# A change to a kernel

A Trainium2 kernel in raw Bass. Each change is traced through the code before it is run; then its result is given, and at the end why.

## The inputs

From the reference program:

~~~python
D_MODEL = 1024
BATCH = 1
SEQ = 512
DEPTH = 1
GRID_W = 64
CTX_LEN = 256
GLA_HEADS = 4
GLA_DK = 64
GLA_DV = 128
GLA_WIDTH = GLA_HEADS * GLA_DV
GATE_RANK = 16
GATE_NORMALIZER = 16.0
CHUNK = 64
POOL_WINDOWS = (2, 4, 8, 16)
POOL_GROUP = 128
POOL_WIDTH = POOL_GROUP * len(POOL_WINDOWS)
MIX_WIDTH = GLA_WIDTH + POOL_WIDTH
Q_COLS = GLA_HEADS * GLA_DK
K_COLS = GLA_HEADS * GLA_DK
V_COLS = GLA_WIDTH
G_COLS = GLA_WIDTH
A_COLS = 2 * GATE_RANK
P_COLS = POOL_WIDTH
OFF_K = Q_COLS
OFF_V = OFF_K + K_COLS
OFF_G = OFF_V + V_COLS
OFF_A = OFF_G + G_COLS
OFF_P = OFF_A + A_COLS
IN_COLS = OFF_P + P_COLS
N_GROUPS = 4
EXPERTS_PER_GROUP = 8
N_EXPERTS = N_GROUPS * EXPERTS_PER_GROUP
TOP_K_INNER = 2
D_EXPERT = 256
EPS = 1e-6
DEPTH_2 = 2
N_A_LAYERS = DEPTH_2 // 2
N_B_LAYERS = DEPTH_2 - N_A_LAYERS
GDN_HEADS = 8
GDN_DK = 128
GDN_DV = 128
GDN_KDIM = GDN_HEADS * GDN_DK
GDN_VDIM = GDN_HEADS * GDN_DV
QKV_DIM = 2 * GDN_KDIM + GDN_VDIM
CONV_WIDTH = 4
SB_HEADS = 8
def setup_inputs(seed=0):
    out = dict(first_inputs(seed))
    for name, value in second_inputs(seed + 1).items():
        if name != "x":
            out[name + "_2"] = value
    return out
def setup_inputs(seed=0):
    import zlib
    import numpy as np
    out = dict(_drawn_inputs(seed))
    spreads = {}
    factors = {'attn_norm_2': 5.377,
     'ffn_norm_2': 5.193,
     'gdn_o_gain_2': 8.0,
     'kv_norm_2': 23.134,
     'k_gain_2': 22.888,
     'sb_q_gain_2': 26.708}
    for name, (base, spread) in spreads.items():
        noise = np.random.default_rng([zlib.crc32(name.encode()), seed]).standard_normal(out[name].shape)
        drawn = base * np.exp(spread * noise) if base else spread * noise
        out[name] = __import__('jax').numpy.asarray(drawn.astype(out[name].dtype))
    for name, factor in factors.items():
        out[name] = (out[name] * factor).astype(out[name].dtype)
    return out
~~~

## The kernel

This version passes the check below. Parts that the changes do not touch are left out, as marked.

~~~python
from contextlib import ExitStack
import numpy as np
import concourse.bass as bass
from concourse import mybir
F32 = mybir.dt.float32
U8 = mybir.dt.uint8
ALU = mybir.AluOpType
ACT = mybir.ActivationFunctionType
AX = mybir.AxisListType
P = 128
D = 1024
KT = D // P
# ... lines 13 to 25 left out
LEVELS = 6
# ... lines 27 to 39 left out
TABLES = Cols([("ident", P), ("ones", P), ("incl", P), ("strict", P), ("after", P),
               ("glaf", P), ("glab", P), ("level", P * (LEVELS + 1)), ("rank", 8), ("resetg", TA), ("resetd", T),
# ... lines 42 to 46 left out
def tables():
# ... lines 48 to 57 left out
    lv = t[:, TABLES["level"]].reshape(P, LEVELS + 1, P)
    for n in range(LEVELS + 1):
        s = 1 << n
        lv[:, n] = (j // (2 * s) == i // (2 * s)) & (j % (2 * s) < s) & (i % (2 * s) >= s)
    t[:, TABLES["level"]] = lv.reshape(P, -1)
# ... lines 63 to 74 left out
def program(nc, xT, ctxT, stream, small, params, heads8, wdec, table, outT):
    with ExitStack() as ctx:
# ... lines 77 to 116 left out
                    src = flat(stream[bass.ds(i * SLOTS + b, 1)].rearrange("a p n -> p a n"))
                sp.dma_start(ring[:, s, :], src).then_inc(block_in[s], 16)
            while issued[0] < SLOTS and issued[0] < upto_block:
                one(issued[0])
                issued[0] += 1
            turns = (upto_block - issued[0]) // SLOTS
            if turns > 1:
                with sp.Fori(0, turns) as i:
                    for j in range(SLOTS):
                        one(issued[0] + j, i)
                issued[0] += turns * SLOTS
            while issued[0] < upto_block:
                one(issued[0])
                issued[0] += 1
        def block_here(pe, b, later=None):
            v = 16 * (b // SLOTS + 1)
            pe.wait_ge(block_in[b % SLOTS], v if later is None else later * 16 + v)
            return ring[:, b % SLOTS, :]
        def dense_tile(pe, w, act, out):
# ... lines 136 to 141 stand in the diff
        x_in = sem("x_in")
        hctx = sb("hctx", [P, KT, CTX])
        hand = ExitStack()
        cs = sb("cs", [P, 8, 2], on=hand)
        cs_ready = sem("cs_ready")
        mod_ready = sem("mod_ready")
        with nc.Block() as block:
            @block.scalar
            def _(act):
                act.dma_start(par[:, :], params).then_inc(small_in, 16)
                act.dma_start(sml[:, :], small).then_inc(small_in, 16)
                act.dma_start(tab[:, :], table).then_inc(small_in, 16)
                act.dma_start(ab8[:, :], heads8).then_inc(small_in, 16)
                act.dma_start(res[:, :, :], xT.rearrange("(k p) t -> p k t", p=P)).then_inc(x_in, 16)
                act.dma_start(hctx[:, :, :], ctxT.rearrange("(k p) t -> p k t", p=P)).then_inc(x_in, 16)
                act.wait_ge(small_in, 64)
                act.activation(cs[:, :, :], par[:, PARAMS["cvec"]].rearrange("p (k c) -> p k c", c=2),
                               ACT.Silu).then_inc(cs_ready, 1)
            @block.sync
            def _(sp):
                load_blocks(sp, STREAM["k"].start + SLOTS)
            @block.tensor
# ... lines 164 to 170 stand in the diff
                            m = pe.matmul(ps[:, 0, 2 * j:2 * j + 2], w[:, k * P:(k + 1) * P], cs[:, k, :],
                                          start=k == 0, stop=k == KT - 1)
                        m.then_inc(blocks_done, 1)
# ... lines 174 to 179 stand in the diff
                                     ps[:, 0, 0:16].rearrange("p (n c) -> p n c", c=2),
                                     par[:, bass.ds(i * 8, 8)].unsqueeze(2).to_broadcast([P, 8, 2]),
                                     ALU.add).then_inc(mod_ready, 1)
        hand.close()
        def norm(name, src, dst, gain, shift=None, n=T, first_wait=None):
            with ExitStack() as st:
                sq = sb(name + "_sq", [P, KT, n], on=st)
                rs = sb(name + "_rs", [P, n], on=st)
                squared, summed, root, scaled = (sem(name + s) for s in ("_squared", "_summed", "_root", "_scaled"))
                with nc.Block() as block:
                    @block.scalar
                    def _(act):
                        if first_wait:
                            act.wait_ge(*first_wait)
                        for k in range(KT):
                            act.activation(sq[:, k, :], src[:, k, :], ACT.Square).then_inc(squared, 1)
                        act.wait_ge(root, 1)
                        act.activation(rs[:, :], rs[:, :], ACT.Sqrt).then_inc(root, 1)
                        if shift is not None:
# ... lines 199 to 202 left out
                    def _(pe):
                        for k in range(KT):
                            pe.wait_ge(squared, k + 1)
                            m = pe.matmul(ps[:, 0, 0:n], ones, sq[:, k, :], start=k == 0, stop=k == KT - 1)
                        m.then_inc(summed, 1)
                    @block.vector
                    def _(ve):
                        ve.wait_ge(summed, 1)
# ... lines 211 to 214 left out
                        ve.wait_ge(squared, KT)
# ... lines 216 to 317 left out
        with nc.Block() as block:
# ... lines 319 to 351 left out
            def _(ve):
# ... lines 353 to 358 left out
                for dp in range(4):
                    pair, back = dp % 2, dp // 2
# ... lines 361 to 377 left out
                    for h in range(2):
                        r = slice(64 * h, 64 * h + 64)
                        step(ve.tensor_tensor(qbm[r, dp, h, :], qT[r, pair, :], e1[r, :], ALU.mult))
                    step(ve.tensor_tensor(kb[:, dp, :], kT[:, pair, 0:T], e2, ALU.mult))
                    step(ve.tensor_tensor(kst[:, dp, :], kT[:, pair, :], lg[:, :], ALU.mult))
# ... lines 383 to 386 left out
        with nc.Block() as block:
            @block.tensor
            def _(pe):
                for s in range(STEPS):
# ... lines 391 to 399 left out
                    for pair in range(2):
                        if s >= 2:
                            pe.wait_ge(ds_used, 8 * (s - 2) + 4 * pair + 4)
                        for d in range(2):
                            c = chunk_of(d, s)
                            m = pe.matmul(ps[:, 2 + u + 2 * pair, d * 256:d * 256 + 256],
                                          kstT[:, u, 2 * d + pair, c % 2, :],
                                          vtok[:, c // 2, pair * 256:pair * 256 + 256], start=True, stop=True)
# ... lines 408 to 421 left out
            def _(ve):
                for s in range(STEPS):
                    for pair in range(2):
                        ve.wait_ge(ds_done, 2 * s + pair + 1)
                        if s:
                            ve.wait_ge(ds_used, 8 * (s - 1) + 4 * pair + 4)
                        for d in range(2):
                            dp = 2 * d + pair
                            c = chunk_of(d, s)
                            for h in range(2):
                                r = slice(64 * h, 64 * h + 64)
                                o = d * 256 + h * P
                                ve.scalar_tensor_tensor(SS[r, dp, s + 1, :], SS[r, dp, s, :], tot[r, dp, c:c + 1],
                                                        ps[r, 2 + s % 2 + 2 * pair, o:o + P],
# ... lines 436 to 440 left out
        sc_zero, sc_done, sc_kept, o_done, o_kept = (sem(n) for n in ("sc_zero", "sc_done", "sc_kept", "o_done", "o_kept"))
        with nc.Block() as block:
# ... lines 443 to 446 left out
            def _(pe):
                for t in range(TT):
# ... lines 449 to 458 left out
                    if t >= 2:
                        pe.wait_ge(o_kept, t - 1)
# ... lines 461 to 474 left out
                    m.then_inc(o_done, 1)
            @block.vector
            def _(ve):
# ... lines 478 to 480 left out
                for t in range(TT):
                    if t >= 2:
                        ve.wait_ge(o_done, t - 1)
# ... lines 484 to 490 left out
            def _(act):
                for t in range(TT):
                    act.wait_ge(o_done, t + 1)
                    act.activation(oT[:, :, t * P:(t + 1) * P],
                                   ps[:, 4 + t % 2, :].rearrange("p (h i) -> p h i", h=4), ACT.Copy).then_inc(o_kept, 1)
# ... lines 496 to 671 left out
        silu_done, act_ready, out_done, acc_done, acc_zero = (
            sem(n) for n in ("silu_done", "act_ready", "out_done", "acc_done", "acc_zero"))
        with nc.Block() as block:
# ... lines 675 to 678 left out
            def _(pe):
                with pe.Fori(0, NEXP // 4) as i:
                    for u in range(4):
# ... lines 682 to 687 left out
                        for n in range(8):
                            t, half = n // 2, n % 2
                            pe.wait_ge(acc_done, e * 8 + n + 1)
# ... lines 691 to 701 left out
                        for f in range(2):
                            act.wait_ge(blocks_done, i * 24 + BE + 6 * u + 2 * f + 1)
                            act.wait_ge(act_ready, i * 8 + 2 * u + f + 1)
                            act.activation(sg[:, f, :], ps[:, 2 * f, :], ACT.Silu).then_inc(silu_done, 1)
            @block.vector
            def _(ve):
                ve.sem_inc(act_ready, 2)
                ve.sem_inc(acc_done, 4)
                ve.memset(acc, 0.0).then_inc(acc_zero, 1)
                ve.wait_ge(acc_zero, 1)
                with ve.Fori(0, NEXP // 4) as i:
                    for u in range(4):
                        for f in range(2):
                            ve.wait_ge(silu_done, i * 8 + 2 * u + f + 1)
                            ve.wait_ge(blocks_done, i * 24 + BE + 6 * u + 2 * f + 2)
                            ve.tensor_tensor(hid[:, f, :], sg[:, f, :], ps[:, 2 * f + 1, :], ALU.mult).then_inc(act_ready, 1)
                        for n in range(8):
                            t, half = n // 2, n % 2
                            if n < 7:
# ... lines 721 to 727 stand in the diff
        y_done, y_added = sem("y_done"), sem("y_added")
        with nc.Block() as block:
            @block.tensor
            def _(pe):
                for k in range(KT):
                    for t in range(TT):
                        m = pe.transpose(ps[:, k, t * P:(t + 1) * P],
                                         acc[:, t, k // 4, (k % 4) * P:(k % 4 + 1) * P], ident)
                    m.then_inc(y_done, 1)
            @block.vector
            def _(ve):
                for k in range(KT):
                    ve.wait_ge(y_done, k + 1)
                    ve.scalar_tensor_tensor(res[:, k, :], ps[:, k, :], mod[:, 40 + k, 0:1], res[:, k, :],
                                            ALU.mult, ALU.add).then_inc(y_added, 1)
        moe.close()
        norm("fin", res, res, lambda k: col("final", k))
        retire()
        norm("gn", res, hn, lambda k: col("attn", k))
# ... lines 747 to 799 left out
                step(ve.nop())
                ve.wait_ge(ab_act, 6)
                step(ve.tensor_tensor(rows[:, 2, :], rows[:, 1, :], rows[:, 3, :], ALU.mult))
                ve.wait_ge(ab_tr, 1)
                ve.tensor_copy(gcols[:, :, :, :].rearrange("p a t h -> p (a t h)"), ps[:, 2, 0:96]).then_inc(ab_cols, 1)
        st = gdn.enter_context(ExitStack())
        cin = sb("cin", [P, 2, 3, T + 3], on=st)
        cv = sb("cv", [P, 2, 3, T], on=st)
        sq = hctx[:, :, :].rearrange("p (u j b) t -> p u j (b t)", u=2, j=2)
        rs = sb("g_rs", [P, 2, 2, T], on=st)
        BG = STREAM["gdn"].start
        cin_zero = sem("cin_zero")
        (copied, gated_z, conv_step, conved, silued, squared, summed, mean_read, rooted, qk_step, qk_done) = (
            [sem(f"g_{n}{u}") for u in range(2)] for n in
            ("copied", "gated_z", "conv_step", "conved", "silued", "squared", "summed", "mean_read", "rooted",
             "qk_step", "qk_done"))
        with nc.Block() as block:
            @block.sync
            def _(sp):
# ... lines 819 to 824 stand in the diff
                with pe.Fori(0, HEADS // 2) as i:
# ... lines 826 to 840 stand in the diff
                with act.Fori(0, HEADS // 2) as i:
# ... lines 842 to 865 stand in the diff
                ve.wait_ge(cin_zero, 1)
# ... lines 867 to 896 stand in the diff
        st.close()
        def tiles(x):
            return x.rearrange("p (n i) -> p n i", n=TT)
        def every_tile(mask):
            return mask.unsqueeze(1).to_broadcast([P, TT, P])
        KD = sb("KD", [P, HEADS, T], on=gdn)
        AT = hn
        st = gdn.enter_context(ExitStack())
        rowm = hctx[:, :, :].rearrange("p (u a b) t -> p u a (b t)", u=2, a=2)
        dm, aT_, bmT, mm_, tn, tT = (sb(f"inv_{n}", [P, 2, T], on=st) for n in ("dm", "aT", "bmT", "m", "t", "tT"))
        ks = sb("ks", [P, 2, T], on=st)
        vs = sml[:, 0:2 * T].rearrange("p (u t) -> p u t", u=2)
        names = ("staged", "rowed", "spread", "diff", "expd", "exprow", "paired", "dve", "qdec", "t_tr", "kv_tr",
                 "t_copy", "kv_ready", "masked", "m_done", "m_copy", "xy_done", "updated", "fin_done", "fin_kept")
        S = {n: [sem(f"i_{n}{u}") for u in range(2)] for n in names}
        with nc.Block() as block:
            @block.scalar
            def _(act):
# ... lines 915 to 952 stand in the diff
            @block.vector
            def _(ve):
                with ve.Fori(0, HEADS // 2) as i:
                    heads = [bass.ds(i * 2 + u, 1) for u in range(2)]
                    def bycol(a, u):
                        return gcols[:, a, :, heads[u]].to_broadcast([P, TT, P])
                    for u in range(2):
                        for a in range(2):
# ... lines 961 to 982 stand in the diff
                            elif step == 3:
                                ins = ve.tensor_tensor(aT_[:, u, :], ps[:, 4 * u + 1, :], aT_[:, u, :], ALU.mult)
                            elif step == 4:
                                ins = ve.tensor_tensor(aT_[:, u, :], ps[:, 4 * u + 2, :], aT_[:, u, :], ALU.mult)
                            elif step == 5:
                                m0 = TABLES.at["level"][0]
                                ins = ve.tensor_tensor(t, at, every_tile(tab[:, m0:m0 + P]), ALU.mult)
# ... lines 990 to 1002 stand in the diff
                                         ).then_inc(S["kv_ready"][u], 1)
                        ve.tensor_tensor(tiles(ks[:, u, :]), ktok, bycol(2, u), ALU.mult).then_inc(S["kv_ready"][u], 1)
# ... lines 1005 to 1018 stand in the diff
            @block.tensor
            def _(pe):
                def four(out, lhsT, rhs):
                    for n in range(TT):
                        c = slice(n * P, (n + 1) * P)
                        m = pe.matmul(out[:, c], lhsT[:, c], rhs[:, c], start=True, stop=True)
                    return m
                with pe.Fori(0, HEADS // 2) as i:
# ... lines 1027 to 1040 stand in the diff
                            m = pe.matmul(B[u][3][:, n * P:(n + 1) * P], ks[:, u, n * P:(n + 1) * P], flat(q),
# ... lines 1042 to 1053 stand in the diff
                            m = pe.transpose(B[u][1][:, c], vs[:, u, c], ident)
# ... lines 1055 to 1072 stand in the diff
        retire()
        st = gdn.enter_context(ExitStack())
        St = sb("St", [P, HEADS, P], on=st)
        vn = sb("vn", [P, HEADS, P], on=st)
        s_zero, ws_done, vn_done, so_done, sd_done, o_kept2 = (
            [sem(f"{n}{g}") for g in range(2)] for n in ("s_zero", "ws_done", "vn_done", "so_done", "sd_done", "o_kept2"))
        s_next = [sem(f"s_next{g}") for g in range(2)]
        with nc.Block() as block:
            @block.tensor
            def _(pe):
                for n in range(TT):
                    c = slice(n * P, (n + 1) * P)
                    for g in range(2):
                        pe.wait_ge(s_next[g], 2 * n + 1)
                        for h in range(4):
                            m = pe.matmul(ps[:, g, h * P:(h + 1) * P], K[:, 4 * g + h, c], St[:, 4 * g + h, :],
                                          start=True, stop=True)
                        m.then_inc(ws_done[g], 1)
                    for g in range(2):
                        pe.wait_ge(vn_done[g], n + 1)
# ... lines 1093 to 1168 left out
        def feed_forward(layer):
            norm(f"fn{layer}", res, hn, lambda k: col("ffn", 8 * layer + k))
            with ExitStack() as st:
# ... lines 1172 to 1177 left out
                with nc.Block() as block:
# ... lines 1179 to 1212 left out
                    def _(ve):
                        ve.sem_inc(act_ready, 4)
# ... lines 1215 to 1238 left out
        def heads_normed(name, src, dst, gain, first_block):
            squared, summed, mean_read, rooted, step, done = (
                sem(f"{name}_{n}") for n in ("squared", "summed", "mean_read", "rooted", "step", "done"))
            with nc.Block() as block:
# ... lines 1243 to 1246 left out
                def _(pe):
                    for q in (0, 4):
# ... lines 1249 to 1252 left out
                        for h in range(q, q + 4):
                            pe.wait_ge(squared, h + 1)
                            if q:
                                pe.wait_ge(mean_read, h - 3)
                            pe.matmul(ps[:, 4 + h % 4, :], ones, sq[:, h, :], start=True, stop=True).then_inc(summed, 1)
                @block.scalar
                def _(act):
                    for q in (0, 4):
                        for h in range(q, q + 4):
                            act.wait_ge(blocks_done, first_block + h + 1)
                            act.activation(sq[:, h, :], ps[:, h % 4, :], ACT.Square).then_inc(squared, 1)
                        for h in range(q, q + 4):
                            act.wait_ge(mean_read, h + 1)
                            act.activation(rs[:, h, :], rs[:, h, :], ACT.Sqrt).then_inc(rooted, 1)
                @block.vector
                def _(ve):
                    for q in (0, 4):
                        for h in range(q, q + 4):
                            ve.wait_ge(summed, h + 1)
                            ve.tensor_scalar(rs[:, h, :], ps[:, 4 + h % 4, :], 1.0 / P, EPS, ALU.mult, ALU.add
                                             ).then_inc(mean_read, 1)
                        for h in range(q, q + 4):
                            ve.wait_ge(rooted, h + 1)
                            ve.reciprocal(rs[:, h, :], rs[:, h, :]).then_inc(step, 1)
                            ve.wait_ge(step, h + 1)
                            ve.wait_ge(squared, h + 1)
# ... lines 1279 to 1298 left out
                act.wait_ge(blocks_done, BV2 + KT)
                for n in range(8):
                    act.activation(mix[:, n, :], ps[:, n, :], ACT.Copy).then_inc(v_kept, 1)
        heads_normed("qh", hn, Q, col("qgain"), STREAM["sbq"].start)
        st.close()
        WIDTH = [T - a * P for a in range(TT)]
        OFF = [sum(WIDTH[:a]) for a in range(TT)]
        PACKED = sum(WIDTH)
        scale = float(P) ** -0.5
        st = sbt.enter_context(ExitStack())
        ks = sb("a_ks", [P, 2, T], on=st)
        vs = sb("a_vs", [P, 2, TT, P], on=st)
        lo, sp_, ln = (sb(f"a_{n}", [P, 2, PACKED], on=st) for n in ("lo", "sp", "ln"))
        names = ("staged", "z_done", "abs_done", "ln_done", "z_read", "summed", "fail_ready", "rest_done", "log_a",
                 "exp_done", "att_ready", "o_done", "o_kept")
        A = {n: [sem(f"a_{n}{u}") for u in range(2)] for n in names}
        with nc.Block() as block:
            @block.scalar
            def _(act):
# ... lines 1318 to 1355 stand in the diff
            @block.vector
# ... lines 1357 to 1377 stand in the diff
                                             ).then_inc(A["log_a"][u], 1)
            @block.tensor
            def _(pe):
# ... lines 1381 to 1394 stand in the diff
                                              tab[:, TABLES["after"]] if a == b else ones,
                                              sp_[:, u, OFF[b]:OFF[b] + WIDTH[b]], start=a == b, stop=a == b,
# ... lines 1397 to 1403 stand in the diff
                        m.then_inc(A["o_done"][u], 1)
        st.close()
        project_out("sbout", Q, STREAM["sbout"].start, None, STREAM["gu1"].start + SLOTS)
        sbt.close()
        feed_forward(1)
        stored = sem("stored")
        with nc.Block() as block:
            @block.sync
            def _(sp):
                sp.dma_start(outT.rearrange("(k p) t -> p k t", p=P), res[:, :, :]).then_inc(stored, 16)
                sp.wait_ge(stored, 16)
def kernel(**inputs):
    import concourse.bacc as bacc
    from concourse.bass_utils import run_bass_kernel_spmd
    a = {k: np.asarray(v) for k, v in inputs.items()}
    def by_tile(w):
        return w.reshape(KT, P, -1, P).transpose(2, 1, 0, 3).reshape(-1, P, 1024)
    def by_row(w):
        return w.reshape(-1, P, 1024)
# ... lines 1423 to 1463 left out
~~~

## The check

Each version is built for the chip and then run in the instruction-level simulator with its race detector on. The run must end, and the outputs must be finite and agree with the reference within bounds. A version can fail by a data race, a semaphore race, a deadlock, NaN or inf, wrong values, a read of memory that it has not written, or a refusal by the build. The simulator fills memory that was never written with NaN and refuses most reads of bytes that still belong to an earlier tile.

## Change 1, to the kernel above

~~~diff
--- before.py
+++ after.py
@@ -136,6 +136,10 @@
             for k in range(KT):
                 m = pe.matmul(out, w[:, k * P:(k + 1) * P], act[:, k, :], start=k == 0, stop=k == KT - 1)
             m.then_inc(blocks_done, 1)
+        def credit(pool, sems):
+            for pair in sems:
+                for s in pair:
+                    pool.sem_inc(s, 1)
         def apart(eng):
             eng.wait_ge(small_in, 64)
         small_in = kept_sem("small_in")
@@ -164,7 +168,7 @@
             def _(pe):
                 pe.wait_ge(cs_ready, 1)
                 with pe.Fori(0, 6) as i:
-                    pe.wait_ge(mod_ready, i)
+                    pe.wait_ge(mod_ready, i + 1)
                     for j in range(SLOTS):
                         w = block_here(pe, j, i)
                         for k in range(KT):
@@ -174,6 +178,7 @@
             @block.vector
             def _(ve):
                 ve.wait_ge(small_in, 64)
+                ve.sem_inc(mod_ready, 1)
                 with ve.Fori(0, 6) as i:
                     ve.wait_ge(blocks_done, i * SLOTS + SLOTS)
                     ve.tensor_tensor(mod[:, bass.ds(i * 8, 8), :],
@@ -721,7 +726,7 @@
                                 ve.wait_ge(out_done, i * 28 + 7 * u + n + 1)
                             else:
                                 ve.wait_ge(blocks_done, i * 24 + BE + 6 * u + 6)
-                            ve.wait_ge(acc_done, i * 32 + 8 * u + n + 4 - 7 if u or n >= 3 else i * 32)
+                            ve.wait_ge(acc_done, i * 32 + max(8 * u + n - 3, 1))
                             ve.scalar_tensor_tensor(acc[:, t, half, :], ps[:, 4 + n % 4, :],
                                                     flat(gates[:, t:t + 1, bass.ds(i * 4 + u, 1)].rearrange("p a n -> p n a")),
                                                     acc[:, t, half, :], ALU.mult, ALU.add).then_inc(acc_done, 1)
@@ -819,6 +824,8 @@
                 load_blocks(sp, STREAM["gdnout"].start + SLOTS)
             @block.gpsimd
             def _(pool):
+                credit(pool, (copied, gated_z, conv_step, conved, silued, squared, summed, mean_read, rooted, qk_step,
+                              qk_done))
                 pool.memset(cin[:, :, :, 0:3], 0.0).then_inc(cin_zero, 1)
             @block.tensor
             def _(pe):
@@ -826,15 +833,15 @@
                     for u in range(2):
                         for j in range(4):
                             if j < 2:
-                                pe.wait_ge(mean_read[u], i * 2)
+                                pe.wait_ge(mean_read[u], i * 2 + 1)
                             elif j == 2:
-                                pe.wait_ge(copied[u], i * 3)
+                                pe.wait_ge(copied[u], i * 3 + 1)
                             else:
-                                pe.wait_ge(gated_z[u], i)
+                                pe.wait_ge(gated_z[u], i + 1)
                             dense_tile(pe, block_here(pe, BG + 4 * u + j, i), hn, ps[:, 4 * u + j, :])
                     for u in range(2):
                         for j in range(2):
-                            pe.wait_ge(squared[u], i * 2 + j + 1)
+                            pe.wait_ge(squared[u], i * 2 + j + 2)
                             pe.matmul(ps[:, 4 * u + j, :], ones, sq[:, u, j, :], start=True, stop=True).then_inc(summed[u], 1)
             @block.scalar
             def _(act):
@@ -842,24 +849,24 @@
                     for u in range(2):
                         for j in range(3):
                             act.wait_ge(blocks_done, i * 8 + BG + 4 * u + j + 1)
-                            act.wait_ge(conved[u], i * 3)
+                            act.wait_ge(conved[u], i * 3 + 1)
                             act.activation(cin[:, u, j, 3:], ps[:, 4 * u + j, :], ACT.Copy).then_inc(copied[u], 1)
                         act.wait_ge(blocks_done, i * 8 + BG + 4 * u + 4)
                         apart(act)
                         act.activation(flat(Z[:, bass.ds(i * 2 + u, 1), :]), ps[:, 4 * u + 3, :], ACT.Silu).then_inc(gated_z[u], 1)
                     for u in range(2):
                         for j in range(3):
-                            act.wait_ge(conved[u], i * 3 + j + 1)
+                            act.wait_ge(conved[u], i * 3 + j + 2)
                             apart(act)
                             out = cv[:, u, j, :] if j < 2 else flat(V[:, bass.ds(i * 2 + u, 1), :])
                             act.activation(out, cv[:, u, j, :], ACT.Silu).then_inc(silued[u], 1)
                         for j in range(2):
-                            act.wait_ge(silued[u], i * 3 + j + 1)
-                            act.wait_ge(summed[u], i * 2)
+                            act.wait_ge(silued[u], i * 3 + j + 2)
+                            act.wait_ge(summed[u], i * 2 + 1)
                             act.activation(sq[:, u, j, :], cv[:, u, j, :], ACT.Square).then_inc(squared[u], 1)
                     for u in range(2):
                         for j in range(2):
-                            act.wait_ge(mean_read[u], i * 2 + j + 1)
+                            act.wait_ge(mean_read[u], i * 2 + j + 2)
                             act.activation(rs[:, u, j, :], rs[:, u, j, :], ACT.Sqrt).then_inc(rooted[u], 1)
             @block.vector
             def _(ve):
@@ -867,30 +874,30 @@
                 with ve.Fori(0, HEADS // 2) as i:
                     for u in range(2):
                         for j in range(3):
-                            ve.wait_ge(copied[u], i * 3 + j + 1)
+                            ve.wait_ge(copied[u], i * 3 + j + 2)
                             if j == 2:
-                                ve.wait_ge(silued[u], i * 3)
+                                ve.wait_ge(silued[u], i * 3 + 1)
                             else:
-                                ve.wait_ge(squared[u], i * 2)
+                                ve.wait_ge(squared[u], i * 2 + 1)
                             for w in range(4):
                                 tap = par[:, bass.ds((i * 2 + u) * 4 + PARAMS.at["conv"][0] + 32 * j + w, 1)]
                                 if w == 0:
                                     ins = ve.tensor_scalar(cv[:, u, j, :], cin[:, u, j, 0:T], tap, None, ALU.mult)
                                 else:
-                                    ve.wait_ge(conv_step[u], i * 9 + 3 * j + w)
+                                    ve.wait_ge(conv_step[u], i * 9 + 3 * j + w + 1)
                                     ins = ve.scalar_tensor_tensor(cv[:, u, j, :], cin[:, u, j, w:w + T], tap,
                                                                   cv[:, u, j, :], ALU.mult, ALU.add)
                                 ins.then_inc(conv_step[u] if w < 3 else conved[u], 1)
                     for u in range(2):
                         for j in range(2):
-                            ve.wait_ge(summed[u], i * 2 + j + 1)
-                            ve.wait_ge(qk_done[u], i * 2)
+                            ve.wait_ge(summed[u], i * 2 + j + 2)
+                            ve.wait_ge(qk_done[u], i * 2 + 1)
                             ve.tensor_scalar(rs[:, u, j, :], ps[:, 4 * u + j, :], EPS, None, ALU.add).then_inc(mean_read[u], 1)
                     for u in range(2):
                         for j in range(2):
-                            ve.wait_ge(rooted[u], i * 2 + j + 1)
+                            ve.wait_ge(rooted[u], i * 2 + j + 2)
                             ve.reciprocal(rs[:, u, j, :], rs[:, u, j, :]).then_inc(qk_step[u], 1)
-                            ve.wait_ge(qk_step[u], i * 2 + j + 1)
+                            ve.wait_ge(qk_step[u], i * 2 + j + 2)
                             ve.scalar_tensor_tensor(flat((Q, K)[j][:, bass.ds(i * 2 + u, 1), :]), cv[:, u, j, :],
                                                     (P ** -0.5, 1.0)[j], rs[:, u, j, :], ALU.mult, ALU.mult
                                                     ).then_inc(qk_done[u], 1)
@@ -915,38 +922,39 @@
                 with act.Fori(0, HEADS // 2) as i:
                     heads = [bass.ds(i * 2 + u, 1) for u in range(2)]
                     for u in range(2):
-                        act.wait_ge(S["fin_done"][u], i)
+                        act.wait_ge(S["fin_done"][u], i + 1)
                         apart(act)
                         act.activation(ks[:, u, :], flat(K[:, heads[u], :]), ACT.Copy).then_inc(S["staged"][u], 1)
                         act.activation(vs[:, u, :], flat(V[:, heads[u], :]), ACT.Copy).then_inc(S["staged"][u], 1)
                     for u in range(2):
-                        act.wait_ge(S["diff"][u], i * 2 + 2)
+                        act.wait_ge(S["diff"][u], i * 2 + 3)
                         act.activation(mm_[:, u, :], ps[:, 4 * u, :], ACT.Exp).then_inc(S["exprow"][u], 1)
                         act.activation(dm[:, u, :], dm[:, u, :], ACT.Exp).then_inc(S["expd"][u], 1)
                     for u in range(2):
-                        act.wait_ge(S["t_tr"][u], i + 1)
+                        act.wait_ge(S["t_tr"][u], i + 2)
                         act.activation(tn[:, u, :], ps[:, 4 * u + 2, :], ACT.Copy).then_inc(S["t_copy"][u], 1)
                     for lv in range(1, LEVELS + 1):
                         for u in range(2):
-                            act.wait_ge(S["m_done"][u], i * LEVELS + lv)
+                            act.wait_ge(S["m_done"][u], i * LEVELS + lv + 1)
                             if lv == 1:
-                                act.wait_ge(S["qdec"][u], i + 1)
+                                act.wait_ge(S["qdec"][u], i + 2)
                             act.activation(mm_[:, u, :], ps[:, 4 * u + 2, :], ACT.Copy).then_inc(S["m_copy"][u], 1)
             @block.gpsimd
             def _(pool):
+                credit(pool, S.values())
                 with pool.Fori(0, HEADS // 2) as i:
                     heads = [bass.ds(i * 2 + u, 1) for u in range(2)]
                     for u in range(2):
-                        pool.wait_ge(S["exprow"][u], i + 1)
-                        pool.wait_ge(S["paired"][u], i + 1)
+                        pool.wait_ge(S["exprow"][u], i + 2)
+                        pool.wait_ge(S["paired"][u], i + 2)
                         apart(pool)
                         q = flat(Q[:, heads[u], :])
                         pool.tensor_tensor(q, q, mm_[:, u, :], ALU.mult).then_inc(S["qdec"][u], 1)
                     for lv in range(1, LEVELS + 1):
                         for u in range(2):
                             if lv == 1:
-                                pool.wait_ge(S["dve"][u], i * 8 + 8)
-                            pool.wait_ge(S["m_done"][u], i * LEVELS + lv - 1)
+                                pool.wait_ge(S["dve"][u], i * 8 + 8 + 1)
+                            pool.wait_ge(S["m_done"][u], i * LEVELS + lv - 1 + 1)
                             m0 = TABLES.at["level"][0] + lv * P
                             pool.tensor_tensor(tiles(bmT[:, u, :]), tiles(aT_[:, u, :]),
                                                every_tile(tab[:, m0:m0 + P]), ALU.mult).then_inc(S["masked"][u], 1)
@@ -961,22 +969,22 @@
                             ve.tensor_scalar(rowm[0:8, u, a, :], rows[:, a, :], tab[0:8, heads[u]], None,
                                              ALU.mult).then_inc(S["rowed"][u], 1)
                     for u in range(2):
-                        ve.wait_ge(S["spread"][u], i + 1)
+                        ve.wait_ge(S["spread"][u], i + 2)
                         ve.tensor_tensor(tiles(dm[:, u, :]), tiles(ps[:, 4 * u, :]), bycol(0, u), ALU.subtract
                                          ).then_inc(S["diff"][u], 1)
                     for u in range(2):
-                        ve.wait_ge(S["diff"][u], i * 2 + 1)
+                        ve.wait_ge(S["diff"][u], i * 2 + 2)
                         ve.tensor_scalar(dm[:, u, :], dm[:, u, :], 0.0, None, ALU.min).then_inc(S["diff"][u], 1)
                     for step in range(8):
                         for u in range(2):
                             d, at, t = tiles(dm[:, u, :]), tiles(aT_[:, u, :]), tiles(tT[:, u, :])
                             if step:
-                                ve.wait_ge(S["dve"][u], i * 8 + step)
+                                ve.wait_ge(S["dve"][u], i * 8 + step + 1)
                             if step == 0:
-                                ve.wait_ge(S["expd"][u], i + 1)
+                                ve.wait_ge(S["expd"][u], i + 2)
                                 ins = ve.tensor_tensor(d, d, every_tile(tab[:, TABLES["incl"]]), ALU.mult)
                             elif step == 1:
-                                ve.wait_ge(S["paired"][u], i + 1)
+                                ve.wait_ge(S["paired"][u], i + 2)
                                 ins = ve.tensor_tensor(flat(AT[:, heads[u], :]), ps[:, 4 * u + 3, :], dm[:, u, :], ALU.mult)
                             elif step == 2:
                                 ins = ve.tensor_tensor(at, d, every_tile(tab[:, TABLES["strict"]]), ALU.mult)
@@ -990,13 +998,13 @@
                             elif step == 6:
                                 ins = ve.tensor_tensor(t, every_tile(ident), t, ALU.subtract)
                             else:
-                                ve.wait_ge(S["exprow"][u], i + 1)
+                                ve.wait_ge(S["exprow"][u], i + 2)
                                 apart(ve)
                                 ins = ve.tensor_copy(egl[:, heads[u], :].rearrange("p a n -> p n a"),
                                                      tiles(mm_[:, u, :])[:, :, P - 1:P])
                             ins.then_inc(S["dve"][u], 1)
                     for u in range(2):
-                        ve.wait_ge(S["kv_tr"][u], i + 1)
+                        ve.wait_ge(S["kv_tr"][u], i + 2)
                         ktok, vtok_ = tiles(ps[:, 4 * u, :]), tiles(ps[:, 4 * u + 1, :])
                         ve.tensor_tensor(flat(KD[:, heads[u], :]).rearrange("p (n i) -> p n i", n=TT), ktok,
                                          tiles(dm[:, u, :])[:, :, P - 1:P].to_broadcast([P, TT, P]), ALU.mult
@@ -1005,14 +1013,14 @@
                         ve.tensor_tensor(tiles(vs[:, u, :]), vtok_, bycol(1, u), ALU.mult).then_inc(S["kv_ready"][u], 1)
                     for lv in range(1, LEVELS + 1):
                         for u in range(2):
-                            ve.wait_ge(S["xy_done"][u], i * LEVELS + lv)
+                            ve.wait_ge(S["xy_done"][u], i * LEVELS + lv + 1)
                             ve.tensor_tensor(tT[:, u, :], tT[:, u, :], ps[:, 4 * u + 2, :], ALU.subtract
                                              ).then_inc(S["updated"][u], 1)
                             if lv < LEVELS:
                                 ve.tensor_tensor(tn[:, u, :], tn[:, u, :], ps[:, 4 * u + 3, :], ALU.subtract
                                                  ).then_inc(S["updated"][u], 1)
                     for u in range(2):
-                        ve.wait_ge(S["fin_done"][u], i + 1)
+                        ve.wait_ge(S["fin_done"][u], i + 2)
                         for n, keep in enumerate((V, K)):
                             ve.tensor_scalar(flat(keep[:, heads[u], :]), ps[:, 4 * u + n, :], 1.0, None, ALU.mult
                                              ).then_inc(S["fin_kept"][u], 1)
@@ -1027,14 +1035,14 @@
                     heads = [bass.ds(i * 2 + u, 1) for u in range(2)]
                     B = [[ps[:, 4 * u + n, :] for n in range(4)] for u in range(2)]
                     for u in range(2):
-                        pe.wait_ge(S["rowed"][u], i * 2 + 2)
-                        pe.wait_ge(S["fin_kept"][u], i * 2)
+                        pe.wait_ge(S["rowed"][u], i * 2 + 2 + 1)
+                        pe.wait_ge(S["fin_kept"][u], i * 2 + 1)
                         for a in range(2):
                             m = pe.matmul(B[u][a], tab[0:8, TABLES["ones"]], rowm[0:8, u, a, :], start=True, stop=True)
                         m.then_inc(S["spread"][u], 1)
                     for u in range(2):
-                        pe.wait_ge(S["staged"][u], i * 2 + 2)
-                        pe.wait_ge(S["updated"][u], i * (2 * LEVELS - 1))
+                        pe.wait_ge(S["staged"][u], i * 2 + 2 + 1)
+                        pe.wait_ge(S["updated"][u], i * (2 * LEVELS - 1) + 1)
                         four(B[u][2], ks[:, u, :], ks[:, u, :])
                         for n in range(TT):
                             q = Q[:, heads[u], n * P:(n + 1) * P]
@@ -1042,12 +1050,12 @@
                                           start=True, stop=True)
                         m.then_inc(S["paired"][u], 1)
                     for u in range(2):
-                        pe.wait_ge(S["dve"][u], i * 8 + 7)
+                        pe.wait_ge(S["dve"][u], i * 8 + 7 + 1)
                         for n in range(TT):
                             c = slice(n * P, (n + 1) * P)
                             m = pe.transpose(B[u][2][:, c], tT[:, u, c], ident)
                         m.then_inc(S["t_tr"][u], 1)
-                        pe.wait_ge(S["exprow"][u], i + 1)
+                        pe.wait_ge(S["exprow"][u], i + 2)
                         for n in range(TT):
                             c = slice(n * P, (n + 1) * P)
                             pe.transpose(B[u][0][:, c], ks[:, u, c], ident)
@@ -1055,18 +1063,18 @@
                         m.then_inc(S["kv_tr"][u], 1)
                     for lv in range(1, LEVELS + 1):
                         for u in range(2):
-                            pe.wait_ge(S["masked"][u], i * LEVELS + lv)
-                            pe.wait_ge(S["t_copy"][u], i + 1)
-                            pe.wait_ge(S["updated"][u], i * (2 * LEVELS - 1) + 2 * (lv - 1))
+                            pe.wait_ge(S["masked"][u], i * LEVELS + lv + 1)
+                            pe.wait_ge(S["t_copy"][u], i + 2)
+                            pe.wait_ge(S["updated"][u], i * (2 * LEVELS - 1) + 2 * (lv - 1) + 1)
                             four(B[u][2], bmT[:, u, :], tn[:, u, :]).then_inc(S["m_done"][u], 1)
                         for u in range(2):
-                            pe.wait_ge(S["m_copy"][u], i * LEVELS + lv)
+                            pe.wait_ge(S["m_copy"][u], i * LEVELS + lv + 1)
                             if lv < LEVELS:
                                 four(B[u][3], tT[:, u, :], mm_[:, u, :])
                             four(B[u][2], mm_[:, u, :], tT[:, u, :]).then_inc(S["xy_done"][u], 1)
                     for u in range(2):
-                        pe.wait_ge(S["updated"][u], i * (2 * LEVELS - 1) + 2 * LEVELS - 1)
-                        pe.wait_ge(S["kv_ready"][u], i * 3 + 3)
+                        pe.wait_ge(S["updated"][u], i * (2 * LEVELS - 1) + 2 * LEVELS - 1 + 1)
+                        pe.wait_ge(S["kv_ready"][u], i * 3 + 3 + 1)
                         four(B[u][0], tT[:, u, :], vs[:, u, :])
                         four(B[u][1], ks[:, u, :], tT[:, u, :]).then_inc(S["fin_done"][u], 1)
         st.close()
@@ -1318,38 +1326,39 @@
                 with act.Fori(0, HEADS // 2) as i:
                     heads = [bass.ds(i * 2 + u, 1) for u in range(2)]
                     for u in range(2):
-                        act.wait_ge(A["o_done"][u], i)
+                        act.wait_ge(A["o_done"][u], i + 1)
                         apart(act)
                         act.activation(ks[:, u, :], flat(K[:, heads[u], :]), ACT.Copy).then_inc(A["staged"][u], 1)
                         act.activation(vs[:, u, :, :], V[:, :, heads[u], :].rearrange("p t a d -> p t (a d)"), ACT.Copy
                                        ).then_inc(A["staged"][u], 1)
                     for u in range(2):
-                        act.wait_ge(A["z_done"][u], i + 1)
+                        act.wait_ge(A["z_done"][u], i + 2)
                         for a in range(TT):
                             act.activation(ln[:, u, OFF[a]:OFF[a] + WIDTH[a]], ps[:, 4 * u + a, 0:WIDTH[a]], ACT.Abs,
                                            scale=scale).then_inc(A["abs_done"][u], 1)
                     for u in range(2):
-                        act.wait_ge(A["abs_done"][u], i * 4 + 4)
+                        act.wait_ge(A["abs_done"][u], i * 4 + 4 + 1)
                         act.activation(ln[:, u, :], ln[:, u, :], ACT.Exp, scale=-1.0).then_inc(A["ln_done"][u], 1)
-                        act.wait_ge(A["ln_done"][u], i * 2 + 1)
+                        act.wait_ge(A["ln_done"][u], i * 2 + 2)
                         act.activation(ln[:, u, :], ln[:, u, :], ACT.Ln, bias=1.0).then_inc(A["ln_done"][u], 1)
                     for u in range(2):
-                        act.wait_ge(A["log_a"][u], i * 4 + 4)
+                        act.wait_ge(A["log_a"][u], i * 4 + 4 + 1)
                         act.activation(lo[:, u, :], lo[:, u, :], ACT.Exp).then_inc(A["exp_done"][u], 1)
                     for u in range(2):
-                        act.wait_ge(A["o_done"][u], i + 1)
+                        act.wait_ge(A["o_done"][u], i + 2)
                         apart(act)
                         act.activation(flat(Q[:, heads[u], :]), ps[:, 4 * u, :], ACT.Copy).then_inc(A["o_kept"][u], 1)
             @block.gpsimd
             def _(pool):
+                credit(pool, A.values())
                 with pool.Fori(0, HEADS // 2) as i:
                     for u in range(2):
-                        pool.wait_ge(A["summed"][u], i * 2 + 2)
+                        pool.wait_ge(A["summed"][u], i * 2 + 2 + 1)
                         for a in range(TT):
                             d = sp_[:, u, OFF[a]:OFF[a] + P]
                             pool.tensor_tensor(d, d, tab[:, TABLES["strict"]], ALU.mult).then_inc(A["fail_ready"][u], 1)
                     for u in range(2):
-                        pool.wait_ge(A["exp_done"][u], i + 1)
+                        pool.wait_ge(A["exp_done"][u], i + 2)
                         for a in range(TT):
                             d = lo[:, u, OFF[a]:OFF[a] + P]
                             pool.tensor_tensor(d, d, tab[:, TABLES["strict"]], ALU.mult).then_inc(A["att_ready"][u], 1)
@@ -1357,21 +1366,21 @@
             def _(ve):
                 with ve.Fori(0, HEADS // 2) as i:
                     for u in range(2):
-                        ve.wait_ge(A["o_done"][u], i)
+                        ve.wait_ge(A["o_done"][u], i + 1)
                         for a in range(TT):
                             c = slice(OFF[a], OFF[a] + WIDTH[a])
                             z = ps[:, 4 * u + a, 0:WIDTH[a]]
-                            ve.wait_ge(A["abs_done"][u], i * 4 + a + 1)
+                            ve.wait_ge(A["abs_done"][u], i * 4 + a + 2)
                             ve.tensor_scalar(lo[:, u, c], z, scale, 0.0, ALU.mult, ALU.min).then_inc(A["z_read"][u], 1)
                             ve.tensor_scalar(sp_[:, u, c], z, scale, 0.0, ALU.mult, ALU.max).then_inc(A["z_read"][u], 1)
                     for u in range(2):
-                        ve.wait_ge(A["z_read"][u], i * 8 + 8)
-                        ve.wait_ge(A["ln_done"][u], i * 2 + 2)
+                        ve.wait_ge(A["z_read"][u], i * 8 + 8 + 1)
+                        ve.wait_ge(A["ln_done"][u], i * 2 + 2 + 1)
                         ve.tensor_tensor(sp_[:, u, :], sp_[:, u, :], ln[:, u, :], ALU.add).then_inc(A["summed"][u], 1)
                         ve.tensor_tensor(lo[:, u, :], lo[:, u, :], ln[:, u, :], ALU.subtract).then_inc(A["summed"][u], 1)
                     for u in range(2):
-                        ve.wait_ge(A["summed"][u], i * 2 + 2)
-                        ve.wait_ge(A["rest_done"][u], i + 1)
+                        ve.wait_ge(A["summed"][u], i * 2 + 2 + 1)
+                        ve.wait_ge(A["rest_done"][u], i + 2)
                         for a in range(TT):
                             c = slice(OFF[a], OFF[a] + WIDTH[a])
                             ve.tensor_tensor(lo[:, u, c], lo[:, u, c], ps[:, 4 * u + a, 0:WIDTH[a]], ALU.subtract
@@ -1381,14 +1390,14 @@
                 with pe.Fori(0, HEADS // 2) as i:
                     heads = [bass.ds(i * 2 + u, 1) for u in range(2)]
                     for u in range(2):
-                        pe.wait_ge(A["staged"][u], i * 2 + 2)
-                        pe.wait_ge(A["o_kept"][u], i)
+                        pe.wait_ge(A["staged"][u], i * 2 + 2 + 1)
+                        pe.wait_ge(A["o_kept"][u], i + 1)
                         for a in range(TT):
                             m = pe.matmul(ps[:, 4 * u + a, 0:WIDTH[a]], ks[:, u, a * P:(a + 1) * P],
                                           flat(Q[:, heads[u], a * P:T]), start=True, stop=True)
                         m.then_inc(A["z_done"][u], 1)
                     for u in range(2):
-                        pe.wait_ge(A["fail_ready"][u], i * 4 + 4)
+                        pe.wait_ge(A["fail_ready"][u], i * 4 + 4 + 1)
                         for a in range(TT):
                             for b in range(a, TT):
                                 m = pe.matmul(ps[:, 4 * u + a, (b - a) * P:WIDTH[a]],
@@ -1397,7 +1406,7 @@
                                               skip_group_check=a != b)
                         m.then_inc(A["rest_done"][u], 1)
                     for u in range(2):
-                        pe.wait_ge(A["att_ready"][u], i * 4 + 4)
+                        pe.wait_ge(A["att_ready"][u], i * 4 + 4 + 1)
                         for a in range(TT):
                             m = pe.matmul(ps[:, 4 * u, a * P:T], vs[:, u, a, :], lo[:, u, OFF[a]:OFF[a] + WIDTH[a]],
                                           start=a == 0, stop=a == 0, skip_group_check=a != 0)
~~~

### Trace

1. Hunks in order.
- `credit` helper: for each listed pair, the given engine does `sem_inc(s, 1)` on member 0, then member 1.
- `mod_ready`: PE wait `i` becomes `i + 1`; VectorE adds `sem_inc(mod_ready, 1)`.
- `acc_done`: one threshold is rewritten as `i * 32 + max(8 * u + n - 3, 1)`.
- GDN block: GpSimd credits eleven pairs; PE, ScalarE and VectorE waits on them rise by 1.
- Inversion block: GpSimd credits every pair in `S` (20 pairs); waits on them rise by 1.
- Attention block: GpSimd credits every pair in `A` (13 pairs); waits rise by 1.
No buffer, bank, shape or operand changes.

2. `mod_ready`. VectorE waits `small_in` 64, adds 1, then enters the loop. PE trip 0 needs 1 (the credit), trip 1 needs 2 (credit plus the first add), trip 5 needs 6. The credit does not depend on PE, so there is no cycle. Credit and later increments both come from VectorE, and each add follows a wait on PE's `blocks_done`, which PE raises only after seeing the credit. This closes.

3. `acc_done`. VectorE adds 4 first. Before (i,u,n) the issued total is 4+32i+8u+n. The previous write of the same `acc` slice was eight updates earlier, needing 4+32i+8u+n-7 = 32i+8u+n-3. The new formula gives that for u=1 (n=0: 32i+5) and for u=0, n=4 (32i+1). For u=0, n<4 it gives 32i+1: at trip 0 the 4 covers it, and at trip 1, n=0, it needs 33 against 36 issued. It is never weaker than the old line and never unreachable.

4. GDN block, values. PE at i=0 passes `mean_read[u]` ≥ 1, `copied[u]` ≥ 1 and `gated_z[u]` ≥ 1 on credits. ScalarE passes `conved[u]` ≥ 1 on its credit, and VectorE needs `copied[u]` ≥ 2, credit plus first copy. At i=1, PE needs `copied` ≥ 4, credit plus three. At i=3, VectorE j=2 needs `copied` ≥ 13, 1+9+3. Every printed wait on the eleven pairs moved by 1.

5. Can a producer's increment arrive before the credit there and stand in for it? The credit order is `copied`, `gated_z`, `conv_step`, `conved`, `silued`, `squared`, `summed`, `mean_read`, `rooted`, `qk_step`, `qk_done`.
- ScalarE increments `copied` and `gated_z` only after `conved[u]` ≥ 1, whose credit is issued later than theirs. VectorE cannot supply that 1, since it waits `copied` first.
- VectorE increments `conv_step` and `conved` after `squared[u]` ≥ 1, credited later than both. `silued` follows `conved`, which follows that same wait.
- `squared` follows `summed[u]` ≥ 1, and PE's `summed` needs `squared` ≥ 2, so only the credit can supply it. `summed` follows `mean_read[u]` ≥ 1.
- `mean_read` follows `qk_done[u]` ≥ 1, the last credit, which also puts the `rooted` and `qk_step` credits first.
Each credit is ordered before the foreign increments of its semaphore. This block closes.

6. Inversion block, values. PE at i=0 needs `rowed` ≥ 3 (1+2), `fin_kept` ≥ 1, `staged` ≥ 3, `updated` ≥ 1. `updated` rises 11 per trip: at i=3 the last wait is 33+11+1 = 45, and 1+44 = 45 are issued. `m_done` at lv=6, i=3 is 18+6+1 = 25 = 1+24. `dve` on GpSimd at i=0 is 9 = 1+8. The threshold arithmetic closes, with no unreachable wait.

7. The same ordering question for `S`, credited `staged`, `rowed`, `spread`, … `fin_done`, `fin_kept`. ScalarE's `staged` follows `fin_done[u]` ≥ 1, credited later. PE's `spread` follows `fin_kept[u]` ≥ 1, the last pair. VectorE's `diff` follows `spread[u]` ≥ 2, so the rest of that chain follows too.

8. `rowed` differs. VectorE opens its trip with `for u`, `for a`, then `ve.tensor_scalar(rowm[0:8, u, a, :], …).then_inc(S["rowed"][u], 1)`; no wait stands before it in this block. GpSimd meanwhile runs `credit(pool, S.values())`, adding 1 to `rowed[0]` and `rowed[1]`. At i=0 nothing orders GpSimd's increment against VectorE's two. The only reader is PE's `pe.wait_ge(S["rowed"][u], i * 2 + 2 + 1)`, which is 3.

9. What can that do? If the credit is early, VectorE's second increment meets 3; if it is late, the credit itself meets 3. Both are possible. The data are safe: all three increments are needed, and VectorE's trip 1 increments come only after `spread` from PE. Values, NaN and hang are therefore excluded. Yet increments from two engines with no order between them reach one wait, and different ones can be the one that meets it. Before the change, `rowed` had VectorE alone as its producer. The Trainium skill does not say how a detector judges a full-sum wait. `small_in` also sums four increments, but those DMAs come from one issuing queue, so it does not settle the two-engine case.

10. Attention block. ScalarE's `staged` and VectorE's `z_read` follow `o_done[u]` ≥ 1, credited after all pairs but `o_kept`; PE's `z_done` follows `o_kept[u]` ≥ 1. `o_kept`'s own producer, ScalarE, needs `o_done` ≥ 2, behind PE's wait on the `o_kept` credit. Values: `z_read` 9 = 1+8, `abs_done` 5 = 1+4, `log_a` 5, `summed` 3, and `o_done` at i=3 is 5 = 1+4. This closes.

11. Weighing. No data race, wrong value or hang follows from any hunk. The one place where the credit is not ordered before another engine's increments is `rowed` in the inversion block, present on every schedule. It matches the check's description of a semaphore race, though a detector that accepts a wait for the full sum would let it pass. The forecast is a semaphore race at `rowed`, with considerable doubt.

Verdict before the run: it fails with a semaphore race (chance of passing: 44 in 100).

### Result

The version passed the check.

## Why change 1 passed

A near version produced NaN or inf:

~~~text
NonfiniteError: dt.float32@inv_dm_set:[[1024, 128], [1, 512]]_acted has 11037 nonfinite elements, 16.84112548828125%
~~~

From that version to this one:

~~~diff
--- before.py
+++ after.py
@@ -928,5 +928,5 @@
                         act.activation(vs[:, u, :], flat(V[:, heads[u], :]), ACT.Copy).then_inc(S["staged"][u], 1)
                     for u in range(2):
-                        act.wait_ge(S["diff"][u], i * 2 + 2)
+                        act.wait_ge(S["diff"][u], i * 2 + 3)
                         act.activation(mm_[:, u, :], ps[:, 4 * u, :], ACT.Exp).then_inc(S["exprow"][u], 1)
                         act.activation(dm[:, u, :], dm[:, u, :], ACT.Exp).then_inc(S["expd"][u], 1)
~~~

The change holds because each credit of 1 is matched by waits raised by 1. The easiest place to break it is `S["diff"][u]`, which VectorE increments twice a trip: after the subtract into `dm`, then after `ALU.min` with 0.0.

With the credit, the count at trip i starts at 2i+1, reaches 2i+2 after the subtract and 2i+3 after the clamp. VectorE's own wait `i * 2 + 2` correctly asks for the subtract alone. ScalarE's `act.wait_ge(S["diff"][u], i * 2 + 3)` asks for the clamp. PE raises `spread` only after the credit of `fin_kept`, the last pair, so the `diff` credit is already in.

The near version left ScalarE at `i * 2 + 2`, which credit plus subtract meet. `act.activation(dm[:, u, :], dm[:, u, :], ACT.Exp)` could then read unclamped differences. Large positive ones overflow, which fits nonfinite elements in `inv_dm` in the message.

`rowed` is safe too. PE's first wait is 3, and before PE passes only the credit and VectorE's two increments exist. In any order, 3 means all three have landed. The deciding rule comes from the code: where a wait depends on increments, its threshold must be at least the credit plus every one of them, and reachable.

On a chip. No chip run of this version is shown, and a pass in the simulator leaves that open.

The trace in hindsight. Steps 9 and 11 went wrong. Steps 8 and 9 found correctly that GpSimd's credit and VectorE's increments of `rowed` are unordered, and that `i * 2 + 2 + 1` needs all three. Step 9 then took a varying last increment as a ground for a semaphore race, and step 11 made that the forecast. A wait for the full sum has one meaning whichever arrives last. Step 11 also says that this matches the check's description of a semaphore race, but the check only names that failure and does not describe it.

Step 9 also set aside `small_in` because its four DMAs share one issuing queue. The Trainium skill's DMA page says completion is not FIFO per issuing engine, so `act.wait_ge(small_in, 64)` is itself a full-sum wait over unordered increments in the passing kernel.

Step 6 declared the threshold arithmetic closed without ever counting `diff`. The two `.then_inc(S["diff"][u], 1)` lines, with the clamp second, show that `i * 2 + 3` is the only value protecting `Exp`. Step 7 mentions `diff` only for credit order.

To carry over. When a semaphore is given an initial credit, recount every wait on it as credit plus the exact increments needed, first where one semaphore marks several stages of the same buffer. An unordered credit is harmless where the wait needs the full sum of all increments that can exist by then.
